# A change to a kernel

A Trainium2 kernel in raw Bass. Each change is traced through the code before it is run; then its result is given, and at the end why.

## The inputs

From the reference program:

~~~python
D_MODEL = 1024
BATCH = 1
SEQ = 512
DEPTH = 1
DEC_BATCH = 1
DEC_SEQ = 512
PAST_LEN = 128
N_HEADS = 8
N_KV_HEADS = 2
Q_GROUP = N_HEADS // N_KV_HEADS
HEAD_DIM = 64
WINDOW = 128
ATTN_BLOCK = 128
ATTN_WIDTH = N_HEADS * HEAD_DIM
KV_WIDTH = N_KV_HEADS * HEAD_DIM
N_FOURIER_GROUPS = 8
FOURIER_GROUP_DIM = 64
FOURIER_WIDTH = N_FOURIER_GROUPS * FOURIER_GROUP_DIM
N_BRANCHES = 2
IN_WIDTH = FOURIER_WIDTH + ATTN_WIDTH + 2 * KV_WIDTH + N_BRANCHES * D_MODEL
PEER_HEADS = 8
PEER_NKEYS = 128
PEER_N_EXPERTS = PEER_NKEYS * PEER_NKEYS
PEER_TOPK = 16
PEER_KEY_DIM = 128
PEER_CHUNK = 128
PLE_DIM = 256
DEEPNORM_ALPHA = (2 * DEPTH) ** 0.25
DEEPNORM_BETA = (8 * DEPTH) ** -0.25
LN_EPS = 1e-5
NEG_INF = -1e30
kernel_name = 'hybrid_fnet_swa_peer_encoder'
_drawn_inputs = setup_inputs
def setup_inputs(seed: int = 0) -> dict:
    key = jax.random.key(seed)
    ks = jax.random.split(key, 24)
    f32 = jnp.float32
    def nrm(k, shape, scale):
        return jax.random.normal(k, shape, f32) * scale
    return {
        'x_prompt': nrm(ks[0], (BATCH, SEQ, D_MODEL), 1.0),
        'x_sample': nrm(ks[1], (DEC_BATCH, DEC_SEQ, D_MODEL), 1.0),
        'p_prompt': nrm(ks[2], (DEPTH, BATCH, SEQ, PLE_DIM), 1.0),
        'p_sample': nrm(ks[3], (DEPTH, DEC_BATCH, DEC_SEQ, PLE_DIM), 1.0),
        'emb_ln_g': 1.0 + nrm(ks[4], (D_MODEL,), 0.02),
        'emb_ln_b': nrm(ks[5], (D_MODEL,), 0.02),
        'w_in': nrm(ks[6], (DEPTH, D_MODEL, IN_WIDTH), D_MODEL ** -0.5),
        'attn_sink': nrm(ks[7], (DEPTH, N_HEADS), 1.0),
        'w_fourier_out': nrm(ks[8], (DEPTH, FOURIER_WIDTH, D_MODEL), FOURIER_WIDTH ** -0.5),
        'w_attn_out': nrm(ks[9], (DEPTH, ATTN_WIDTH, D_MODEL), ATTN_WIDTH ** -0.5),
        'w_out': nrm(ks[10], (DEPTH, D_MODEL, D_MODEL), DEEPNORM_BETA * D_MODEL ** -0.5),
        'ln1_g': 1.0 + nrm(ks[11], (DEPTH, D_MODEL), 0.02),
        'ln1_b': nrm(ks[12], (DEPTH, D_MODEL), 0.02),
        'peer_w_q': nrm(ks[13], (DEPTH, D_MODEL, PEER_HEADS * 2 * PEER_KEY_DIM), D_MODEL ** -0.5),
        'peer_keys': nrm(ks[14], (DEPTH, PEER_HEADS, 2, PEER_NKEYS, PEER_KEY_DIM), PEER_KEY_DIM ** -0.5),
        'peer_u': nrm(ks[15], (DEPTH, PEER_N_EXPERTS, D_MODEL), D_MODEL ** -0.5),
        'peer_v': nrm(ks[16], (DEPTH, PEER_N_EXPERTS, D_MODEL), DEEPNORM_BETA),
        'ple_w_gate': nrm(ks[17], (DEPTH, D_MODEL, D_MODEL), D_MODEL ** -0.5),
        'ple_w_proj': nrm(ks[18], (DEPTH, PLE_DIM, D_MODEL), DEEPNORM_BETA * PLE_DIM ** -0.5),
        'ln2_g': 1.0 + nrm(ks[19], (DEPTH, D_MODEL), 0.02),
        'ln2_b': nrm(ks[20], (DEPTH, D_MODEL), 0.02),
    }
def setup_inputs(seed=0):
    import zlib
    import numpy as np
    out = dict(_drawn_inputs(seed))
    spreads = {}
    factors = {'attn_sink': 6.114, 'ln2_g': 2.835, 'ln2_b': 2.949}
    for name, (base, spread) in spreads.items():
        noise = np.random.default_rng([zlib.crc32(name.encode()), seed]).standard_normal(out[name].shape)
        drawn = base * np.exp(spread * noise) if base else spread * noise
        out[name] = __import__('jax').numpy.asarray(drawn.astype(out[name].dtype))
    for name, factor in factors.items():
        out[name] = (out[name] * factor).astype(out[name].dtype)
    return out
~~~

## The kernel

This version passes the check below. Parts that the changes do not touch are left out, as marked.

~~~python
from contextlib import ExitStack
import concourse.bass as bass
from concourse import mybir
F32 = mybir.dt.float32
F32R = mybir.dt.float32r
U32 = mybir.dt.uint32
ALU = mybir.AluOpType
ACT = mybir.ActivationFunctionType
AX_X = mybir.AxisListType.X
P = 128
SEQS = 2
T = 512
NT = T // P
D = 1024
KD = D // P
HEADS, KV_HEADS, HEAD_DIM = 8, 2, 64
Q_GROUP = HEADS // KV_HEADS
WINDOW = 128
FOURIER = 512
FT = FOURIER // P
GROUP_DIM = 64
PEER_HEADS, NKEYS, TOPK = 8, 128, 16
# ... lines 23 to 25 left out
ALPHA = 2 ** 0.25
LN_EPS = 1e-5
NEG_INF = -1e30
LOWEST = -3.0e38
FQK_TILES = FT + FT + KV_HEADS
V_TILE = FQK_TILES
MERGE_AT = V_TILE + 1
OUT_AT = MERGE_AT + 3 * KD
QUERY_AT = OUT_AT + KD
PLE_AT = QUERY_AT + SIDES
LAYER_TILES = PLE_AT + 2 * (KD // 2 + 1)
# ... lines 37 to 55 stand in the diff
def encoder(nc, x, p_t, weights, u_t, v_rows, keys_t, sink, emb_g, emb_b, ln1_g, ln1_b, ln2_g, ln2_b,
            identity, key_iota, group_dft, token_dft, attn_bias, out):
    ln_params = [(emb_g, emb_b), (ln1_g, ln1_b), (ln2_g, ln2_b)]
    with ExitStack() as ctx:
        def sb(name, shape, dt=F32, scope=ctx):
            return scope.enter_context(nc.sbuf_tensor(name, shape, dt))
        def sem(name):
            return ctx.enter_context(nc.semaphore(name))
# ... lines 64 to 68 left out
        resid = sb("resid", [P, NT, D])
        ln_gb = sb("ln_gb", [P, 2, D])
# ... lines 71 to 73 left out
        xt_hi = sb("xt_hi", [P, KD, T], F32R)
        xt_lo = sb("xt_lo", [P, KD, T], F32R)
        bn = sb("bn", [P, NT, 2, 6])
        mv = sb("mv", [P, NT, 2])
        var_eps = sb("var_eps", [P, NT])
        std = sb("std", [P, NT])
        rstd = sb("rstd", [P, NT])
        with ExitStack() as mix:
            fm_hi = sb("fm_hi", [P, FT, T], F32R, mix)
            fm_lo = sb("fm_lo", [P, FT, T], F32R, mix)
            o_hi = sb("o_hi", [P, FT, T], F32R, mix)
            o_lo = sb("o_lo", [P, FT, T], F32R, mix)
            with ExitStack() as four:
                pq = sb("pq", [P, NT, 2, FOURIER], F32, four)
                dft = sb("dft", [P, 2, NT, T], F32, four)
            m_hi = sb("m_hi", [P, KD, T], F32R, mix)
# ... lines 90 to 96 stand in the diff
                probs_t = sb("probs_t", [P, 3, Q_GROUP * P], F32, att)
                row_max = sb("row_max", [P, 2, Q_GROUP], F32, att)
                neg_max = sb("neg_max", [P, 2, Q_GROUP], F32, att)
                sink_ex = sb("sink_ex", [P, 2, Q_GROUP], F32, att)
# ... lines 101 to 106 left out
        with ExitStack() as route:
# ... lines 108 to 137 left out
            with ExitStack() as spread:
                g_tile = sb("g_tile", [P, NKEYS, P], F32, spread)
                hot_col = sb("hot_col", [P, 2, BATCH, P], F32R, spread)
                hot_row = sb("hot_row", [P, 2, BATCH, P], F32, spread)
                gated_hi = sb("gated_hi", [P, 2, BATCH, P], F32R, spread)
                gated_lo = sb("gated_lo", [P, 2, BATCH, P], F32R, spread)
# ... lines 144 to 152 left out
        ps = ctx.enter_context(nc.psum_tensor("ps", [P, 8, T], F32))
        consts_in, mix_in, keys_in, pt_in = sem("consts_in"), sem("mix_in"), sem("keys_in"), sem("pt_in")
        x_in = [sem(f"x_in{tt}") for tt in range(NT)]
        gb_in = sem("gb_in")
        stored = [sem(f"stored{tt}") for tt in range(NT)]
        w_in = [sem(f"w_in{k}") for k in range(2)]
# ... lines 159 to 167 stand in the diff
        sc_ps, sc_copied, max_made, exp_made, probs_made = (
            sem("sc_ps"), sem("sc_copied"), sem("max_made"), sem("exp_made"), sem("probs_made"))
        pt_ps, pt_copied, o_ps, o_hi_made, o_lo_made = (
# ... lines 171 to 177 stand in the diff
        pt_hi_made, pt_lo_made, sig_p_made, ple_added = (
            sem("pt_hi_made"), sem("pt_lo_made"), sem("sig_p_made"), sem("ple_added"))
        tile_copied, tile_read = sem("tile_copied"), sem("tile_read")
        gate_x_made, gate_e_made, chosen_made = sem("gate_x_made"), sem("gate_e_made"), sem("chosen_made")
        chosen_ps, chosen_copied = sem("chosen_ps"), sem("chosen_copied")
        hot_made = sem("hot_made")
        hot_used = sem("hot_used")
        g_copied = sem("g_copied")
        g_stored = sem("g_stored")
        act_made = sem("act_made")
        act_stored = [sem(f"act_stored{k}") for k in range(2)]
        v_in, act_back, g_back = ([sem(f"{n}{k}") for k in range(2)] for n in ("v_in", "act_back", "g_back"))
        ga_made = sem("ga_made")
        a_hi_made, a_lo_made = sem("a_hi_made"), sem("a_lo_made")
# ... lines 192 to 198 stand in the diff
        def slot_free(m):
            return m + 1
        def made(m):
            return m + 3
# ... lines 203 to 207 left out
        def _(sp):
# ... lines 209 to 232 left out
            def first_pass(s, n, count):
                mu = s * STREAM + LAYER_TILES
                for e in range(count):
                    load_u(s, n + e + 2, (mu + e) % 2)
                    store_act(s, n + e, e % 2)
# ... lines 238 to 254 left out
            for s in range(SEQS):
# ... lines 256 to 275 left out
                load_u(s, 0, (base + LAYER_TILES) % 2)
                load_ln(s, 2)
                load_u(s, 1, (base + LAYER_TILES + 1) % 2)
# ... lines 279 to 286 stand in the diff
                if s + 1 < SEQS:
                    for e in range(2):
                        m = base + STREAM + e
# ... lines 290 to 305 left out
        def _(act):
            act.sem_inc(fqk_copied, 2)
            act.sem_inc(q_copied, 2)
            act.sem_inc(g_copied, 4)
            act.sem_inc(act_made, 2)
            def split_w(m, slot):
# ... lines 312 to 346 stand in the diff
                    for h in range(Q_GROUP):
                        act.activation(probs[:, u % 2, h, 0:w], probs[:, u % 2, h, 0:w], ACT.Exp,
                                       bias=neg_max[:, u % 2, h:h + 1], accum_out=row_sum[:, u % 2, h:h + 1])
                    act.activation(sink_ex[:, u % 2, :], sink_ex[:, u % 2, :], ACT.Exp).then_inc(exp_made, 1)
                def outputs_hi(u):
                    g, blk = u % 2, u // 2
                    act.wait_ge(o_ps, UNITS * s + u + 1)
# ... lines 354 to 364 stand in the diff
                    nk = len(key_tiles(u // 2))
# ... lines 366 to 371 stand in the diff
                        m = base + MERGE_AT + 3 * j
                        for gate in range(2):
                            split_w(6 * i + m + gate + 1, (m + gate + 1) % 2)
                            act.wait_ge(w_used, made(6 * i + m + gate))
# ... lines 376 to 378 left out
                        split_w(6 * i + m + 3, (m + 3) % 2)
                        act.wait_ge(merged_made, s * KD + 2 * i + j + 1)
# ... lines 381 to 388 stand in the diff
                    act.wait_ge(w_used, made(m + n))
                    act.wait_ge(key_ps, SIDES * s + n + j + 1)
                    act.activation(q_t[:, j, :], ps[:, 4 + j, :], ACT.Copy).then_inc(q_copied, 1)
# ... lines 392 to 408 left out
                def first_pass(n, e, last=False):
                    if not last or s + 1 < SEQS:
                        split_w(mu + n + e + 1, (mu + e + 1) % 2)
                    act.wait_ge(w_used, made(mu + n + e))
                    act.wait_ge(act_stored[e % 2], slot_left(e0 + n + e, e % 2))
                    act.activation(act_t[:, e % 2, :], ps[:, e % 2, :], ACT.Gelu).then_inc(act_made, 1)
                def take_tile(tt):
# ... lines 416 to 418 left out
                    act.activation(tile_sc[:], score[:, tt, :, :], ACT.Copy).then_inc(tile_copied, 1)
                def chosen_out(tt):
                    act.wait_ge(chosen_ps, NT * s + tt + 1)
                    act.activation(all_t[:, :, cols_of(tt)], ps[:, 2, 0:3 * P].rearrange("p (a t) -> p a t", a=3), ACT.Copy).then_inc(chosen_copied, 1)
                act.wait_ge(ple_added, 2 * (s + 1))
# ... lines 424 to 432 stand in the diff
                            if tt + 1 < NT:
                                take_tile(tt + 1)
                    act.wait_ge(gate_x_made, NT * s + tt + 1)
                    act.activation(gate_e[:], gate_x[:], ACT.Exp).then_inc(gate_e_made, 1)
                with act.Fori(0, SETTLE_TILES // 2) as i:
                    for e in range(2):
# ... lines 439 to 457 stand in the diff
                first_pass(EXPERT_TILES - 2, 0)
                first_pass(EXPERT_TILES - 2, 1, last=True)
                def second_pass(n, slot):
                    act.wait_ge(v_in[slot], landed(e0 + n, slot))
# ... lines 462 to 470 left out
        def _(pool):
            pool.sem_inc(w_lo_made, 2)
            pool.sem_inc(v_lo_made, 2)
            def split_w(m, slot):
                pool.wait_ge(w_hi_made, m + 1)
                pool.tensor_tensor(w_lo[:, slot, :], w_raw[:, slot, :], w_hi[:, slot, :].bitcast(F32), ALU.subtract).then_inc(w_lo_made, 1)
# ... lines 477 to 479 left out
            for s in range(SEQS):
                first, last = s * STREAM + (1 if s else 0), s * STREAM + STREAM + (1 if s + 1 < SEQS else 0)
# ... lines 482 to 486 left out
                with pool.Fori(0, EXPERT_TILES // 2) as i:
                    for slot in range(2):
                        split_v(2 * i + s * EXPERT_TILES + slot, slot)
        @block.vector
        def _(dve):
# ... lines 492 to 535 stand in the diff
                    at = 0 if blk else P
# ... lines 537 to 543 stand in the diff
                    dve.tensor_reduce(row_max[:, u % 2, :], probs[:, u % 2, :, 0:w], AX_X, ALU.max)
                    dve.drain()
                    sk = sinks[:, Q_GROUP * g:Q_GROUP * g + Q_GROUP]
                    dve.tensor_tensor(row_max[:, u % 2, :], row_max[:, u % 2, :], sk, ALU.max)
                    dve.drain()
                    dve.tensor_scalar(neg_max[:, u % 2, :], row_max[:, u % 2, :], -1.0, None, ALU.mult)
                    dve.tensor_tensor(sink_ex[:, u % 2, :], sk, row_max[:, u % 2, :], ALU.subtract).then_inc(max_made, 1)
                def normalise(u):
                    w = P * len(key_tiles(u // 2))
                    dve.wait_ge(exp_made, UNITS * s + u + 1)
                    dve.tensor_tensor(row_inv[:, u % 2, :], row_sum[:, u % 2, :], sink_ex[:, u % 2, :], ALU.add)
                    dve.drain()
                    dve.reciprocal(row_inv[:, u % 2, :], row_inv[:, u % 2, :])
                    dve.drain()
                    for h in range(Q_GROUP):
                        d = dve.tensor_scalar(probs[:, u % 2, h, 0:w], probs[:, u % 2, h, 0:w], row_inv[:, u % 2, h:h + 1], None, ALU.mult)
                    d.then_inc(probs_made, 1)
                def outputs_lo(u):
                    g, blk = u % 2, u // 2
                    dve.wait_ge(o_hi_made, 2 * (UNITS * s + u + 1))
# ... lines 564 to 578 stand in the diff
                        dve.wait_ge(w_used, made(6 * i + m + 2))
                        dve.wait_ge(sig_made, 2 * KD * s + 4 * i + 2 * j + 2)
                        for gate in range(2):
                            dve.tensor_tensor(gated[:, j, gate, :], ps[:, 4 * j + 2 + gate, :], sig[:, j, gate, :], ALU.mult)
                        dve.drain()
                        dve.tensor_tensor(merged[:, j, :], gated[:, j, 0, :], gated[:, j, 1, :], ALU.add).then_inc(merged_made, 1)
                        dve.wait_ge(m_hi_made, KD * s + 2 * i + j + 1)
# ... lines 586 to 600 stand in the diff
                    dve.wait_ge(key_ps, 2 + SIDES * s + n + j + 1)
                    dve.tensor_copy(score[:, :, bass.ds(n + j, 1), :].rearrange("p t a n -> p t (a n)"),
# ... lines 603 to 685 left out
                with dve.Fori(0, NT * BATCHES // 2) as i:
                    for j in range(2):
                        def spread_out(values):
                            return values.unsqueeze(2).to_broadcast([P, BATCH, P])
                        t0 = 2 * BATCH * i + BATCH * j
# ... lines 691 to 697 left out
                e0 = s * EXPERT_TILES
                def second_pass(n, slot):
                    dve.wait_ge(act_back[slot], landed(e0 + n, slot))
                    dve.wait_ge(g_back[slot], landed(e0 + n, slot))
                    dve.tensor_tensor(ga[:, slot, :], act_in[:, slot, :], g_in[:, slot, :], ALU.mult).then_inc(ga_made, 1)
                    dve.wait_ge(a_hi_made, e0 + n + 1)
                    dve.tensor_tensor(a_lo[:, slot, :], ga[:, slot, :], a_hi[:, slot, :].bitcast(F32), ALU.subtract).then_inc(a_lo_made, 1)
# ... lines 705 to 716 stand in the diff
            pe.sem_inc(key_ps, 2)
            pe.sem_inc(hot_used, 2)
            pe.sem_inc(down_done, 2)
            def three(where, lh, ll, rh, rl, first, last):
# ... lines 721 to 723 left out
            def columns(where, slot, act_hi, act_lo, k0=0, kn=KD):
                for k in range(kn):
                    w = slice((k0 + k) * P, (k0 + k + 1) * P)
                    mm = three(where, w_hi[:, slot, w], w_lo[:, slot, w], act_hi[:, k, :], act_lo[:, k, :], k == 0, k == kn - 1)
                return mm
            def rows(bank, slot, act_hi, act_lo, k0, first, last):
# ... lines 730 to 735 left out
            def turn(use, s):
                for tt in range(NT):
                    pe.wait_ge(ln_done, NT * (3 * (use // 2) + use % 2) + tt + 1)
                    for half in range(2):
                        n = 2 * tt + half
                        if n >= 4:
                            pe.wait_ge(xt_lo_made, 2 * NT * use + n - 3)
                        for k in range(4):
                            mm = pe.transpose(ps[:, n % 4, k * P:(k + 1) * P], resid[:, tt, (4 * half + k) * P:(4 * half + k + 1) * P], ident[:])
                        mm.then_inc(xt_ps, 1)
                pe.wait_ge(xt_lo_made, 2 * NT * (use + 1))
            pe.wait_ge(consts_in, 48)
            for s in range(SEQS):
                base = s * STREAM
# ... lines 750 to 759 left out
                pe.wait_ge(w_lo_made, made(m))
                for tt in range(NT):
                    for k in range(KD):
                        w = slice(k * P, (k + 1) * P)
# ... lines 764 to 787 stand in the diff
                    if u:
# ... lines 789 to 804 stand in the diff
                        pe.wait_ge(pt_copied, UNITS * s + u)
                    for k in range(len(seen)):
# ... lines 807 to 820 stand in the diff
                        pe.wait_ge(m_lo_made, KD * s + 2 * i + j + 1)
                        for gate in range(2):
                            pe.wait_ge(w_lo_made, made(6 * i + m + gate))
                            columns(ps[:, 4 * j + gate, :], (m + gate) % 2, xt_hi, xt_lo).then_inc(w_used, 1)
# ... lines 825 to 867 left out
                e0 = s * EXPERT_TILES
                mu = base + LAYER_TILES
                pe.wait_ge(ple_added, 2 * (s + 1))
                def first_pass(n, e):
                    pe.wait_ge(w_lo_made, made(mu + n + e))
                    pe.wait_ge(act_made, e0 + n + e + 1)
                    columns(ps[:, e % 2, :], (mu + e) % 2, xt_hi, xt_lo).then_inc(w_used, 1)
                def turn_chosen(tt):
# ... lines 876 to 878 left out
                    for k in range(3):
                        mm = pe.transpose(ps[:, 2, cols_of(k)], chosen[:, k, :], ident[:])
# ... lines 881 to 889 stand in the diff
                    for e in range(2):
# ... lines 891 to 910 stand in the diff
                pe.wait_ge(act_made, 2 + e0 + EXPERT_TILES)
                pe.wait_ge(g_copied, 4 + 2 * NT * BATCHES * (s + 1))
                def second_pass(n, slot, first=False, last=False):
                    pe.wait_ge(a_lo_made, e0 + n + 1)
                    pe.wait_ge(v_lo_made, 2 + e0 + n + 1)
                    for o in range(OUTS):
# ... lines 917 to 922 stand in the diff
                with pe.Fori(0, EXPERT_TILES // 2 - 2) as i:
                    for slot in range(2):
                        second_pass(2 * i + 2 + slot, slot)
                second_pass(EXPERT_TILES - 2, 0)
# ... lines 927 to 932 left out
def _weight_stream(np, w_in, w_fo, w_ao, w_out, w_q, w_gate, w_proj):
    q0, k0, v0, g0 = FOURIER, 2 * FOURIER, 2 * FOURIER + KV_HEADS * HEAD_DIM, 2 * FOURIER + 2 * KV_HEADS * HEAD_DIM
    tiles = [_column_tile(np, w_in, np.arange(c * P, (c + 1) * P)) for c in range(2 * FT)]
    for g in range(KV_HEADS):
        head = np.arange(k0 + g * HEAD_DIM, k0 + (g + 1) * HEAD_DIM)
# ... lines 938 to 943 left out
        tiles.append(np.concatenate([_column_tile(np, w_fo, here), _column_tile(np, w_ao, here)], axis=1))
    tiles += [_row_tile(np, w_out, k, half) for half in range(2) for k in range(KD // 2)]
    tiles += [_column_tile(np, w_q, np.arange(n * P, (n + 1) * P)) for n in range(SIDES)]
    for half in range(2):
# ... lines 948 to 953 left out
    norm = 1.0 / np.sqrt(T * GROUP_DIM)
    group_dft = np.zeros((P, 2 * P))
    for b in range(P // GROUP_DIM):
        at = slice(b * GROUP_DIM, (b + 1) * GROUP_DIM)
# ... lines 958 to 994 left out
~~~

## The check

Each version is built for the chip and then run in the instruction-level simulator with its race detector on. The run must end, and the outputs must be finite and agree with the reference within bounds. A version can fail by a data race, a semaphore race, a deadlock, NaN or inf, wrong values, a read of memory that it has not written, or a refusal by the build. The simulator fills memory that was never written with NaN and refuses most reads of bytes that still belong to an earlier tile. The race detector takes semaphore waits and drains, with what follows from them, as order. Queue order serves between TensorE's matmuls and transposes, except in the row-tile case below; on another engine it does not order a compute instruction's write after an earlier compute instruction's read, whatever the distance. It also counts as data races, when nothing orders them, two engines on one PSUM bank and 32-partition quadrant, reads included; two matmuls from different row tiles of one tiling mode into one bank and quadrant; and two Pool instructions in which different Q7 cores both read or both write the same 16 partitions, the cores being counted from each operand's start partition. A wait on an engine's compute instruction covers its earlier compute instructions. Most reads of SBUF or PSUM bytes last written under another tensor's name are refused, padding included.

## Change 1, to the kernel above

~~~diff
--- before.py
+++ after.py
@@ -37,19 +37,22 @@
 EXPERT_TILES = NKEYS
 STREAM = LAYER_TILES + EXPERT_TILES
 OUTS = NT * 2
-CHOICE_TILES = 8
-LOOP_TILES, LOOP_BATCHES = 10, 8
+CHOICE_TILES = 10
+LOOP_TILES = 20
+CHOICE_PAIRS = [(0, CHOICE_TILES // 4), (CHOICE_TILES // 4, CHOICE_TILES // 2)]
 UNITS = NT * KV_HEADS
 BATCH = 8
 BATCHES = P // BATCH
-STEPS = BATCHES // LOOP_BATCHES
 SETTLE_TILES = 4
 SPREAD_AT = NT * CHOICE_TILES + SETTLE_TILES
-LAST_AT = SPREAD_AT + NT * STEPS * LOOP_TILES
-ORDER = ([("tile", e) for e in range(5)]
-         + [("batch", 0), ("tile", 5), ("batch", 1), ("batch", 2), ("tile", 6), ("batch", 3), ("tile", 7),
-            ("batch", 4), ("batch", 5), ("tile", 8), ("batch", 6), ("tile", 9), ("batch", 7)])
-assert len(ORDER) == LOOP_TILES + LOOP_BATCHES
+LAST_AT = SPREAD_AT + NT * LOOP_TILES
+ALONE = 9
+ORDER = [("tile", e) for e in range(ALONE)]
+for at in range(BATCHES):
+    ORDER.append(("batch", at))
+    before, after = (n * (LOOP_TILES - ALONE) // BATCHES for n in (at, at + 1))
+    ORDER += [("tile", ALONE + e) for e in range(before, after)]
+assert len(ORDER) == LOOP_TILES + BATCHES
 assert LAST_AT < EXPERT_TILES and (EXPERT_TILES - LAST_AT) % 2 == 0
 def key_tiles(blk):
     return [b for b in (blk - 1, blk, blk + 1) if 0 <= b < NT]
@@ -90,7 +93,8 @@
             m_lo = sb("m_lo", [P, KD, T], F32R, mix)
             gdft = sb("gdft", [P, 2 * P], F32, mix)
             with ExitStack() as att:
-                fqk = sb("fqk", [P, FQK_TILES, T], F32, att)
+                fqk = sb("fqk", [P, 2 * FT, T], F32, att)
+                k_half = sb("k_half", [P, KV_HEADS, 2, T], F32, att)
                 v_dup = sb("v_dup", [P, NT, KV_HEADS, 2, HEAD_DIM], F32, att)
                 bias = sb("bias", [P, HEADS, 3 * P], F32, att)
                 probs = sb("probs", [P, 2, Q_GROUP, 3 * P], F32, att)
@@ -159,9 +163,10 @@
         w_hi_made = sem("w_hi_made")
         w_lo_made = sem("w_lo_made")
         w_used = sem("w_used")
-        var_made, std_made, ln_done, scaled = sem("var_made"), sem("std_made"), sem("ln_done"), sem("scaled")
+        var_made, std_made, ln_done = sem("var_made"), sem("std_made"), sem("ln_done")
         xt_ps, xt_hi_made, xt_lo_made = sem("xt_ps"), sem("xt_hi_made"), sem("xt_lo_made")
         fqk_copied = sem("fqk_copied")
+        k_zeroed = sem("k_zeroed")
         v_copied = sem("v_copied")
         pq_ps, pq_copied, fm_ps, fm_hi_made, fm_lo_made = (
             sem("pq_ps"), sem("pq_copied"), sem("fm_ps"), sem("fm_hi_made"), sem("fm_lo_made"))
@@ -171,7 +176,6 @@
             sem("pt_ps"), sem("pt_copied"), sem("o_ps"), sem("o_hi_made"), sem("o_lo_made"))
         sig_made, merged_made, m_hi_made = sem("sig_made"), sem("merged_made"), sem("m_hi_made")
         m_lo_made = sem("m_lo_made")
-        mixed = sem("mixed")
         q_copied = sem("q_copied")
         key_ps = sem("key_ps")
         key_copied = sem("key_copied")
@@ -192,7 +196,7 @@
         v_hi_made = sem("v_hi_made")
         v_lo_made = sem("v_lo_made")
         down_done = sem("down_done")
-        outs_added = sem("outs_added")
+        out_ps, outs_added = sem("out_ps"), sem("outs_added")
         block = ctx.enter_context(nc.Block())
         def cols_of(tt):
             return slice(tt * P, (tt + 1) * P)
@@ -279,8 +283,7 @@
                 with sp.Fori(0, SPREAD_AT // 2) as i:
                     first_pass(s, 2 * i, 2)
                 with sp.Fori(0, NT) as tt:
-                    with sp.Fori(0, STEPS) as i:
-                        first_pass(s, SPREAD_AT + STEPS * LOOP_TILES * tt + LOOP_TILES * i, LOOP_TILES)
+                    first_pass(s, SPREAD_AT + LOOP_TILES * tt, LOOP_TILES)
                     store_gates(s, tt)
                 with sp.Fori(0, (EXPERT_TILES - LAST_AT) // 2 - 1) as i:
                     first_pass(s, LAST_AT + 2 * i, 2)
@@ -312,35 +315,49 @@
                 act.wait_ge(w_in[slot], landed(m, slot))
                 act.wait_ge(w_used, slot_free(m))
                 act.activation(w_hi[:, slot, :], w_raw[:, slot, :], ACT.Copy).then_inc(w_hi_made, 1)
-            def norm(use):
-                act.wait_ge(var_made, use + 1)
-                act.activation(std[:], var_eps[:], ACT.Sqrt).then_inc(std_made, 1)
-            def turn(use):
-                for n in range(2 * NT):
+            def deviation(use, tt):
+                act.wait_ge(var_made, NT * use + tt + 1)
+                act.activation(std[:, tt:tt + 1], var_eps[:, tt:tt + 1], ACT.Sqrt).then_inc(std_made, 1)
+            def turn(use, tt):
+                for n in (2 * tt, 2 * tt + 1):
                     act.wait_ge(xt_ps, 2 * NT * use + n + 1)
-                    act.activation(xt_hi[:, 4 * (n % 2):4 * (n % 2) + 4, cols_of(n // 2)],
+                    act.activation(xt_hi[:, 4 * (n % 2):4 * (n % 2) + 4, cols_of(tt)],
                                    ps[:, n % 4, :].rearrange("p (k t) -> p k t", k=4), ACT.Copy).then_inc(xt_hi_made, 1)
+            def norm(use, turns=None):
+                deviation(use, 0)
+                for tt in range(NT):
+                    if tt + 1 < NT:
+                        deviation(use, tt + 1)
+                    if turns is not None and tt:
+                        turn(turns, tt - 1)
+                if turns is not None:
+                    turn(turns, NT - 1)
             for s in range(SEQS):
                 base = s * STREAM
                 if s == 0:
                     split_w(0, 0)
-                norm(3 * s)
-                turn(2 * s)
-                with act.Fori(0, FQK_TILES // 2) as i:
+                norm(3 * s, turns=2 * s)
+                with act.Fori(0, FT) as i:
                     for j in range(2):
                         m = base + j
                         split_w(2 * i + m + 1, (m + 1) % 2)
                         act.wait_ge(w_used, made(2 * i + m))
                         act.activation(fqk[:, bass.ds(2 * i + j, 1), :].rearrange("p a t -> p (a t)"), ps[:, 4 + j, :], ACT.Copy).then_inc(fqk_copied, 1)
+                act.wait_ge(k_zeroed, s + 1)
+                for g in range(KV_HEADS):
+                    m = base + 2 * FT + g
+                    split_w(m + 1, (m + 1) % 2)
+                    act.wait_ge(w_used, made(m))
+                    for odd in range(2):
+                        rows = slice(64 * odd, 64 * odd + 64)
+                        a = act.activation(k_half[rows, g, odd, :], ps[rows, 4 + g, :], ACT.Copy)
+                    a.then_inc(fqk_copied, 1)
                 split_w(base + V_TILE + 1, (base + V_TILE + 1) % 2)
                 for n in range(2 * NT):
                     tt, ch = n // 2, n % 2
                     act.wait_ge(pq_ps, 2 * NT * s + n + 1)
                     act.activation(pq[:, tt, :, 256 * ch:256 * ch + 256].rearrange("p q (c f) -> p c q f", c=2),
-                                   ps[:, n % 4, :].rearrange("p (c q f) -> p c q f", c=2, q=2), ACT.Copy).then_inc(pq_copied, 1)
-                for c in range(FT):
-                    act.wait_ge(fm_ps, FT * s + c + 1)
-                    act.activation(fm_hi[:, c, :], ps[:, 4 + c % 2, :], ACT.Copy).then_inc(fm_hi_made, 1)
+                                   ps[:, 4 + n % 4, :].rearrange("p (c q f) -> p c q f", c=2, q=2), ACT.Copy).then_inc(pq_copied, 1)
                 def exps(u):
                     w = P * len(key_tiles(u // 2))
                     act.wait_ge(max_made, UNITS * s + u + 1)
@@ -354,11 +371,9 @@
                     for half in range(2):
                         rows = slice(64 * half, 64 * half + 64)
                         act.activation(o_hi[rows, 2 * g:2 * g + 2, cols_of(blk)],
-                                       ps[rows, 7, :].rearrange("p (a b q) -> p a b q", a=2, b=2)[:, :, half, :], ACT.Copy).then_inc(o_hi_made, 1)
+                                       ps[rows, 3, :].rearrange("p (a b q) -> p a b q", a=2, b=2)[:, :, half, :], ACT.Copy).then_inc(o_hi_made, 1)
                 exps(0)
                 for u in range(UNITS):
-                    if u + 1 < UNITS:
-                        exps(u + 1)
                     act.wait_ge(pt_ps, UNITS * s + u + 1)
                     if u:
                         act.wait_ge(o_ps, UNITS * s + u)
@@ -366,6 +381,12 @@
                     for k in range(nk):
                         a = act.activation(probs_t[:, k, :], ps[:, 4 + k, :], ACT.Copy)
                     a.then_inc(pt_copied, 1)
+                    if u + 1 < UNITS:
+                        exps(u + 1)
+                    if u % 2:
+                        c = u // 2
+                        act.wait_ge(fm_ps, FT * s + c + 1)
+                        act.activation(fm_hi[:, c, :], ps[:, 7, :], ACT.Copy).then_inc(fm_hi_made, 1)
                     outputs_hi(u)
                 with act.Fori(0, KD // 2) as i:
                     for j in range(2):
@@ -381,8 +402,7 @@
                         act.activation(m_hi[:, bass.ds(2 * i + j, 1), :].rearrange("p a t -> p (a t)"), merged[:, j, :], ACT.Copy).then_inc(m_hi_made, 1)
                 for m in range(base + OUT_AT, base + QUERY_AT):
                     split_w(m + 1, (m + 1) % 2)
-                norm(3 * s + 1)
-                turn(2 * s + 1)
+                norm(3 * s + 1, turns=2 * s + 1)
                 def query(n, j):
                     m = base + QUERY_AT + j
                     split_w(m + 1 + n, (m + 1) % 2)
@@ -424,9 +444,9 @@
                 take_tile(0)
                 for tt in range(NT):
                     for half in range(2):
-                        with act.Fori(0, CHOICE_TILES // 4) as i:
+                        with act.Fori(*CHOICE_PAIRS[half]) as i:
                             for e in range(2):
-                                first_pass(CHOICE_TILES * tt + CHOICE_TILES // 2 * half + 2 * i, e)
+                                first_pass(CHOICE_TILES * tt + 2 * i, e)
                         if half == 0:
                             if tt:
                                 chosen_out(tt - 1)
@@ -439,19 +459,18 @@
                         first_pass(NT * CHOICE_TILES + 2 * i, e)
                 chosen_out(NT - 1)
                 with act.Fori(0, NT) as tt:
-                    with act.Fori(0, STEPS) as i:
-                        n = SPREAD_AT + STEPS * LOOP_TILES * tt + LOOP_TILES * i
-                        for kind, at in ORDER:
-                            if kind == "tile":
-                                first_pass(n, at)
-                                continue
-                            done = NT * BATCHES * s + BATCHES * tt + LOOP_BATCHES * i + at
-                            act.wait_ge(hot_used, 2 + done + 1)
-                            act.wait_ge(g_stored, 16 * (NT * s + tt) + 16)
-                            for half in range(2):
-                                t0 = BATCH * LOOP_BATCHES * i + BATCH * at + 4 * half
-                                act.activation(g_tile[:, :, bass.ds(t0, 4)].rearrange("p i t -> p t i"),
-                                               ps[:, 4 + 2 * (at % 2) + half, :].rearrange("p (t i) -> p t i", t=4), ACT.Copy).then_inc(g_copied, 1)
+                    n = SPREAD_AT + LOOP_TILES * tt
+                    for kind, at in ORDER:
+                        if kind == "tile":
+                            first_pass(n, at)
+                            continue
+                        done = NT * BATCHES * s + BATCHES * tt + at
+                        act.wait_ge(hot_used, 2 + done + 1)
+                        act.wait_ge(g_stored, 16 * (NT * s + tt) + 16)
+                        for half in range(2):
+                            t0 = BATCH * at + 4 * half
+                            act.activation(g_tile[:, :, t0:t0 + 4].rearrange("p i t -> p t i"),
+                                           ps[:, 4 + 2 * (at % 2) + half, :].rearrange("p (t i) -> p t i", t=4), ACT.Copy).then_inc(g_copied, 1)
                 with act.Fori(0, (EXPERT_TILES - LAST_AT) // 2 - 1) as i:
                     for e in range(2):
                         first_pass(LAST_AT + 2 * i, e)
@@ -492,44 +511,55 @@
             dve.sem_inc(m_lo_made, 2)
             dve.sem_inc(key_copied, 2)
             dve.sem_inc(ga_made, 2)
-            def norm(use, s, from_dram):
-                for tt in range(NT):
-                    if from_dram:
-                        dve.wait_ge(x_in[tt], 16 * (s + 1))
-                    for half in range(2):
-                        dve.bn_stats(bn[:, tt, half, :], resid[:, tt, half * T:(half + 1) * T])
+            def statistics(tt, half):
+                dve.bn_stats(bn[:, tt, half, :], resid[:, tt, half * T:(half + 1) * T])
+            def variance(tt):
                 dve.drain()
-                for tt in range(NT):
-                    dve.bn_aggr(mv[:, tt, :], bn[:, tt, :, :].rearrange("p a b -> p (a b)"))
+                dve.bn_aggr(mv[:, tt, :], bn[:, tt, :, :].rearrange("p a b -> p (a b)"))
                 dve.drain()
-                dve.tensor_scalar(var_eps[:], mv[:, :, 1], LN_EPS, None, ALU.add).then_inc(var_made, 1)
-                dve.wait_ge(std_made, use + 1)
-                dve.reciprocal(rstd[:], std[:])
+                dve.tensor_scalar(var_eps[:, tt:tt + 1], mv[:, tt, 1:2], LN_EPS, None, ALU.add).then_inc(var_made, 1)
+            def normalised(use, tt):
+                dve.wait_ge(std_made, NT * use + tt + 1)
+                dve.reciprocal(rstd[:, tt:tt + 1], std[:, tt:tt + 1])
+                dve.wait_ge(gb_in, 32 * (use + 1))
+                there = resid[:, tt, :]
+                dve.scalar_tensor_tensor(out=there, in0=there, scalar=mv[:, tt, 0:1], in1=ln_gb[:, 0, :], op0=ALU.subtract, op1=ALU.mult)
                 dve.drain()
-                dve.wait_ge(gb_in, 32 * (use + 1))
-                for tt in range(NT):
-                    dve.tensor_scalar(resid[:, tt, :], resid[:, tt, :], mv[:, tt, 0:1], rstd[:, tt:tt + 1], ALU.subtract, ALU.mult)
-                    dve.drain()
-                    dve.tensor_tensor(resid[:, tt, :], resid[:, tt, :], ln_gb[:, 0, :], ALU.mult)
-                    dve.drain()
-                    dve.tensor_tensor(resid[:, tt, :], resid[:, tt, :], ln_gb[:, 1, :], ALU.add).then_inc(ln_done, 1)
-            def turn(use):
-                for n in range(2 * NT):
+                dve.scalar_tensor_tensor(out=there, in0=there, scalar=rstd[:, tt:tt + 1], in1=ln_gb[:, 1, :],
+                                         op0=ALU.mult, op1=ALU.add).then_inc(ln_done, 1)
+            def turn(use, tt):
+                for n in (2 * tt, 2 * tt + 1):
                     dve.wait_ge(xt_hi_made, 2 * NT * use + n + 1)
-                    there = (slice(None), slice(4 * (n % 2), 4 * (n % 2) + 4), cols_of(n // 2))
+                    there = (slice(None), slice(4 * (n % 2), 4 * (n % 2) + 4), cols_of(tt))
                     dve.tensor_tensor(xt_lo[there], ps[:, n % 4, :].rearrange("p (k t) -> p k t", k=4),
                                       xt_hi[there].bitcast(F32), ALU.subtract).then_inc(xt_lo_made, 1)
-            dve.wait_ge(consts_in, 48)
+            def norm(use, prepare, turns=None):
+                prepare(0)
+                variance(0)
+                for tt in range(NT):
+                    if tt + 1 < NT:
+                        prepare(tt + 1)
+                        variance(tt + 1)
+                    normalised(use, tt)
+                    if turns is not None and tt:
+                        turn(turns, tt - 1)
+                if turns is not None:
+                    turn(turns, NT - 1)
             for s in range(SEQS):
                 base = s * STREAM
-                norm(3 * s, s, True)
-                turn(2 * s)
+                def input_in(tt):
+                    dve.wait_ge(x_in[tt], 16 * (s + 1))
+                    for half in range(2):
+                        statistics(tt, half)
+                norm(3 * s, input_in, turns=2 * s)
+                dve.wait_ge(consts_in, 48)
+                for g in range(KV_HEADS):
+                    dve.memset(k_half[64:128, g, 0, :], 0.0)
+                    d = dve.memset(k_half[0:64, g, 1, :], 0.0)
+                d.then_inc(k_zeroed, 1)
                 dve.wait_ge(w_used, made(base + V_TILE))
                 for dup in range(2):
                     dve.tensor_copy(v_dup[:, :, :, dup, :], ps[:, 6, :].rearrange("p (t g d) -> p t g d", t=NT, g=KV_HEADS)).then_inc(v_copied, 1)
-                for c in range(FT):
-                    dve.wait_ge(fm_hi_made, FT * s + c + 1)
-                    dve.tensor_tensor(fm_lo[:, c, :], ps[:, 4 + c % 2, :], fm_hi[:, c, :].bitcast(F32), ALU.subtract).then_inc(fm_lo_made, 1)
                 def scores(u):
                     g, blk = u % 2, u // 2
                     w = P * len(key_tiles(blk))
@@ -537,7 +567,7 @@
                     dve.wait_ge(sc_ps, UNITS * s + u + 1)
                     if u >= 2:
                         dve.wait_ge(pt_ps, UNITS * s + u - 1)
-                    dve.scalar_tensor_tensor(out=probs[:, u % 2, :, 0:w], in0=ps[:, 0:4, 0:w], scalar=HEAD_DIM ** -0.5,
+                    dve.scalar_tensor_tensor(out=probs[:, u % 2, :, 0:w], in0=ps[:, 0:3, :].rearrange("p b n -> p (b n)")[:, 0:Q_GROUP * w].rearrange("p (h n) -> p h n", h=Q_GROUP), scalar=HEAD_DIM ** -0.5,
                                              in1=bias[:, Q_GROUP * g:Q_GROUP * g + Q_GROUP, at:at + w],
                                              op0=ALU.mult, op1=ALU.add).then_inc(sc_copied, 1)
                     dve.drain()
@@ -564,15 +594,21 @@
                     for half in range(2):
                         rows = slice(64 * half, 64 * half + 64)
                         dve.tensor_tensor(o_lo[rows, 2 * g:2 * g + 2, cols_of(blk)],
-                                          ps[rows, 7, :].rearrange("p (a b q) -> p a b q", a=2, b=2)[:, :, half, :],
+                                          ps[rows, 3, :].rearrange("p (a b q) -> p a b q", a=2, b=2)[:, :, half, :],
                                           o_hi[rows, 2 * g:2 * g + 2, cols_of(blk)].bitcast(F32), ALU.subtract).then_inc(o_lo_made, 1)
                 dve.wait_ge(mix_in, 48 * (s + 1))
                 scores(0)
                 for u in range(UNITS):
+                    normalise(u)
+                    if u:
+                        outputs_lo(u - 1)
                     if u + 1 < UNITS:
                         scores(u + 1)
-                    normalise(u)
-                    outputs_lo(u)
+                    if u % 2:
+                        c = u // 2
+                        dve.wait_ge(fm_hi_made, FT * s + c + 1)
+                        dve.tensor_tensor(fm_lo[:, c, :], ps[:, 7, :], fm_hi[:, c, :].bitcast(F32), ALU.subtract).then_inc(fm_lo_made, 1)
+                outputs_lo(UNITS - 1)
                 with dve.Fori(0, KD // 2) as i:
                     for j in range(2):
                         m = base + MERGE_AT + 3 * j
@@ -586,15 +622,16 @@
                         there = m_hi[:, bass.ds(2 * i + j, 1), :].rearrange("p a t -> p (a t)")
                         dve.tensor_tensor(m_lo[:, bass.ds(2 * i + j, 1), :].rearrange("p a t -> p (a t)"), merged[:, j, :],
                                           there.bitcast(F32), ALU.subtract).then_inc(m_lo_made, 1)
-                for half in range(2):
-                    dve.wait_ge(w_used, made(base + OUT_AT + 4 * half + 3))
-                    for tt in range(NT):
-                        there = resid[:, tt, half * T:(half + 1) * T]
-                        dve.scalar_tensor_tensor(out=there, in0=there, scalar=ALPHA, in1=ps[:, 4 * half + tt, :],
-                                                 op0=ALU.mult, op1=ALU.add).then_inc(mixed, 1)
-                dve.drain()
-                norm(3 * s + 1, s, False)
-                turn(2 * s + 1)
+                def mixed_in(tt, half):
+                    there = resid[:, tt, half * T:(half + 1) * T]
+                    dve.scalar_tensor_tensor(out=there, in0=there, scalar=ALPHA, in1=ps[:, 4 * half + tt, :], op0=ALU.mult, op1=ALU.add)
+                    dve.drain()
+                    statistics(tt, half)
+                dve.wait_ge(w_used, made(base + OUT_AT + 3))
+                for tt in range(NT):
+                    mixed_in(tt, 0)
+                dve.wait_ge(w_used, made(base + OUT_AT + 7))
+                norm(3 * s + 1, lambda tt: mixed_in(tt, 1), turns=2 * s + 1)
                 for tt in range(NT):
                     dve.tensor_scalar(resid[:, tt, :], resid[:, tt, :], ALPHA, None, ALU.mult)
                 def scores_out(n, j):
@@ -705,12 +742,19 @@
                 with dve.Fori(0, EXPERT_TILES // 2) as i:
                     for slot in range(2):
                         second_pass(2 * i + slot, slot)
-                dve.wait_ge(down_done, 2 + e0 + EXPERT_TILES)
-                for o in range(OUTS):
-                    there = resid[:, o // 2, (o % 2) * T:(o % 2 + 1) * T]
-                    dve.tensor_tensor(there, ps[:, o, :], there, ALU.add).then_inc(outs_added, 1)
-                dve.drain()
-                norm(3 * s + 2, s, False)
+                def experts_in(tt):
+                    for half in range(2):
+                        o = 2 * tt + half
+                        there = resid[:, tt, half * T:(half + 1) * T]
+                        if o < OUTS - 1:
+                            dve.wait_ge(out_ps, (OUTS - 1) * s + o + 1)
+                        else:
+                            dve.wait_ge(down_done, 2 + e0 + EXPERT_TILES)
+                        dve.tensor_tensor(there, ps[:, o, :], there, ALU.add).then_inc(outs_added, 1)
+                    dve.drain()
+                    for half in range(2):
+                        statistics(tt, half)
+                norm(3 * s + 2, experts_in)
         @block.tensor
         def _(pe):
             pe.sem_inc(w_used, 2)
@@ -764,24 +808,6 @@
                         mm = three(ps[:, 6, cols_of(tt)], xt_hi[:, k, cols_of(tt)], xt_lo[:, k, cols_of(tt)],
                                    w_hi[:, m % 2, w], w_lo[:, m % 2, w], k == 0, k == KD - 1)
                 mm.then_inc(w_used, 1)
-                pe.wait_ge(mix_in, 48 * (s + 1))
-                pe.wait_ge(fqk_copied, 2 + FQK_TILES * (s + 1))
-                for n in range(2 * NT):
-                    tt, ch = n // 2, n % 2
-                    if n >= 4:
-                        pe.wait_ge(pq_copied, 2 * NT * s + n - 3)
-                    for c in range(2):
-                        mm = pe.matmul(ps[:, n % 4, c * 2 * P:(c + 1) * 2 * P], fqk[:, 2 * ch + c, cols_of(tt)], gdft[:], start=True, stop=True)
-                    mm.then_inc(pq_ps, 1)
-                pe.wait_ge(pq_copied, 2 * NT * (s + 1))
-                for c in range(FT):
-                    if c >= 2:
-                        pe.wait_ge(fm_lo_made, FT * s + c - 1)
-                    for part_ in range(2):
-                        for tt in range(NT):
-                            mm = pe.matmul(ps[:, 4 + c % 2, :], pq[:, tt, part_, cols_of(c)], dft[:, part_, tt, :],
-                                           start=(part_ == 0 and tt == 0), stop=(part_ == 1 and tt == NT - 1))
-                    mm.then_inc(fm_ps, 1)
                 def scores(u):
                     g, blk = u % 2, u // 2
                     seen = key_tiles(blk)
@@ -789,16 +815,38 @@
                         pe.wait_ge(sc_copied, UNITS * s + u)
                     for h in range(Q_GROUP):
                         head = Q_GROUP * g + h
-                        half = slice(64 * (head % 2), 64 * (head % 2) + 64)
-                        mm = pe.matmul(ps[:, h, 0:P * len(seen)], fqk[half, FT + head // 2, cols_of(blk)],
-                                       fqk[half, 2 * FT + g, seen[0] * P:(seen[-1] + 1) * P], start=True, stop=True)
+                        at, end = h * P * len(seen), (h + 1) * P * len(seen)
+                        key = seen[0] * P
+                        while at < end:
+                            n = min(end, (at // T + 1) * T) - at
+                            mm = pe.matmul(ps[:, at // T, at % T:at % T + n], fqk[:, FT + head // 2, cols_of(blk)],
+                                           k_half[:, g, head % 2, key:key + n], start=True, stop=True)
+                            at, key = at + n, key + n
                     mm.then_inc(sc_ps, 1)
+                def fourier_tokens(c, part):
+                    if c and part == 0:
+                        pe.wait_ge(fm_lo_made, FT * s + c)
+                    for tt in range(NT):
+                        mm = pe.matmul(ps[:, 7, :], pq[:, tt, part, cols_of(c)], dft[:, part, tt, :],
+                                       start=(part == 0 and tt == 0), stop=(part == 1 and tt == NT - 1))
+                    if part:
+                        mm.then_inc(fm_ps, 1)
+                pe.wait_ge(mix_in, 48 * (s + 1))
+                pe.wait_ge(fqk_copied, 2 + FQK_TILES * (s + 1))
+                scores(0)
                 pe.wait_ge(v_copied, 2 * (s + 1))
-                pe.wait_ge(fm_lo_made, FT * (s + 1))
-                scores(0)
+                for n in range(2 * NT):
+                    tt, ch = n // 2, n % 2
+                    if n >= 4:
+                        pe.wait_ge(pq_copied, 2 * NT * s + n - 3)
+                    for c in range(2):
+                        mm = pe.matmul(ps[:, 4 + n % 4, c * 2 * P:(c + 1) * 2 * P], fqk[:, 2 * ch + c, cols_of(tt)], gdft[:], start=True, stop=True)
+                    mm.then_inc(pq_ps, 1)
                 for u in range(UNITS):
                     if u + 1 < UNITS:
                         scores(u + 1)
+                    if u == 0:
+                        pe.wait_ge(pq_copied, 2 * NT * (s + 1))
                     g, seen = u % 2, key_tiles(u // 2)
                     pe.wait_ge(probs_made, UNITS * s + u + 1)
                     if u:
@@ -807,14 +855,16 @@
                         for h in range(Q_GROUP):
                             mm = pe.transpose(ps[:, 4 + k, cols_of(h)], probs[:, u % 2, h, k * P:(k + 1) * P], ident[:])
                     mm.then_inc(pt_ps, 1)
+                    fourier_tokens(u // 2, u % 2)
                     pe.wait_ge(pt_copied, UNITS * s + u + 1)
                     if u:
                         pe.wait_ge(o_lo_made, 2 * (UNITS * s + u))
                     for k, b in enumerate(seen):
-                        mm = pe.matmul(ps[:, 7, :], v_dup[:, b, g, :, :].rearrange("p a d -> p (a d)"), probs_t[:, k, :],
+                        mm = pe.matmul(ps[:, 3, :], v_dup[:, b, g, :, :].rearrange("p a d -> p (a d)"), probs_t[:, k, :],
                                        start=(k == 0), stop=(k == len(seen) - 1))
                     mm.then_inc(o_ps, 1)
                 pe.wait_ge(o_lo_made, 2 * UNITS * (s + 1))
+                pe.wait_ge(fm_lo_made, FT * (s + 1))
                 with pe.Fori(0, KD // 2) as i:
                     for j in range(2):
                         m = base + MERGE_AT + 3 * j
@@ -881,9 +931,9 @@
                     mm.then_inc(chosen_ps, 1)
                 for tt in range(NT):
                     for half in range(2):
-                        with pe.Fori(0, CHOICE_TILES // 4) as i:
+                        with pe.Fori(*CHOICE_PAIRS[half]) as i:
                             for e in range(2):
-                                first_pass(CHOICE_TILES * tt + CHOICE_TILES // 2 * half + 2 * i, e)
+                                first_pass(CHOICE_TILES * tt + 2 * i, e)
                         if half == 0 and tt:
                             turn_chosen(tt - 1)
                 with pe.Fori(0, SETTLE_TILES // 2) as i:
@@ -891,20 +941,19 @@
                         first_pass(NT * CHOICE_TILES + 2 * i, e)
                 turn_chosen(NT - 1)
                 with pe.Fori(0, NT) as tt:
-                    with pe.Fori(0, STEPS) as i:
-                        n = SPREAD_AT + STEPS * LOOP_TILES * tt + LOOP_TILES * i
-                        for kind, at in ORDER:
-                            if kind == "tile":
-                                first_pass(n, at)
-                                continue
-                            done = NT * BATCHES * s + BATCHES * tt + LOOP_BATCHES * i + at
-                            pe.wait_ge(hot_made, done + 1)
-                            pe.wait_ge(g_copied, 2 * done + 2)
-                            for b in range(BATCH):
-                                where = ps[:, 4 + 2 * (at % 2) + b // 4, cols_of(b % 4)]
-                                pe.matmul(where, hot_col[:, at % 2, b, :], gated_hi[:, at % 2, b, :], start=True, stop=False)
-                                mm = pe.matmul(where, hot_col[:, at % 2, b, :], gated_lo[:, at % 2, b, :], start=False, stop=True)
-                            mm.then_inc(hot_used, 1)
+                    n = SPREAD_AT + LOOP_TILES * tt
+                    for kind, at in ORDER:
+                        if kind == "tile":
+                            first_pass(n, at)
+                            continue
+                        done = NT * BATCHES * s + BATCHES * tt + at
+                        pe.wait_ge(hot_made, done + 1)
+                        pe.wait_ge(g_copied, 2 * done + 2)
+                        for b in range(BATCH):
+                            where = ps[:, 4 + 2 * (at % 2) + b // 4, cols_of(b % 4)]
+                            pe.matmul(where, hot_col[:, at % 2, b, :], gated_hi[:, at % 2, b, :], start=True, stop=False)
+                            mm = pe.matmul(where, hot_col[:, at % 2, b, :], gated_lo[:, at % 2, b, :], start=False, stop=True)
+                        mm.then_inc(hot_used, 1)
                 with pe.Fori(0, (EXPERT_TILES - LAST_AT) // 2) as i:
                     for e in range(2):
                         first_pass(LAST_AT + 2 * i, e)
@@ -917,6 +966,8 @@
                         tt, half = o // 2, slice((o % 2) * T, (o % 2 + 1) * T)
                         mm = three(ps[:, o, :], a_hi[:, slot, cols_of(tt)], a_lo[:, slot, cols_of(tt)],
                                    v_hi[:, slot, half], v_lo[:, slot, half], first, last)
+                        if last and o < OUTS - 1:
+                            mm.then_inc(out_ps, 1)
                     mm.then_inc(down_done, 1)
                 second_pass(0, 0, first=True)
                 second_pass(1, 1)
~~~

### Trace

1. Hunks in order.
- Constants: CHOICE_TILES 10, LOOP_TILES 20, CHOICE_PAIRS, ORDER rebuilt, STEPS gone.
- SBUF: `fqk` cut to 8 tiles, `k_half` [P,2,2,T] added.
- Semaphores: `scaled`, `mixed` out; `k_zeroed`, `out_ps` in.
- SP: one `first_pass` of 20 per tt.
- ACT: per-tile `deviation`/`turn`, K copies into `k_half`, pq from banks 4-7, o from bank 3, fm from bank 7, exps moved.
- DVE: per-tile norm, memsets, packed score view, new attention order, `mixed_in`, `experts_in`.
- PE: Fourier blocks moved, packed scores in banks 0-2, AV in bank 3, `out_ps` increments.

2. Tile counts. SPREAD_AT = 4·10+4 = 44. LAST_AT = 44+4·20 = 124, leaving 4, which is even. The pairs (0,2) and (2,5) give local tiles 0-3 and 4-9. For tt=3 the last is 39, and settle takes 40-43. ORDER has 9 lone tiles, then 16 batches with 11 tiles at n·11//16; batch 15 is followed by tile 19. Tiles ascend, 20+16=36. Bases 44, 64, 84, 104 are even, so slot parity `(mu+e)%2` holds.

3. Can the G store stall? SP issues tile 19's store and then `store_gates`. ACT finishes batch 15 before tile 19, so the copies it would need exist. At the next tt, ACT waits `g_stored` after 9 tiles, by which time SP has passed the store. PE waits `g_copied >= 2*done+2`; with 4 preset, that means copies through batch done-2, matching the two bank pairs. No cycle.

4. Space. Att grows by 4 KiB. `fqk` 16384 + `k_half` 8192 + `v_dup` 4096 + `bias` 12288 + `probs` 12288 + `probs_t` 6144 = 59392. fm/o/m come to 65536, `gdft` 1024, `resid` 16384, `ln_gb` 8192, xt 32768, small norm tensors 272: 183568. Three weight buffers of two 4 KiB slots (24576, declarations left out), five row tensors 160 and about 1056 for constants give about 209360, against about 208 KiB. The margin is some 3.6 KB; the unseen declarations leave this inexact, and nothing printed exceeds it.

5. K tiles. The ACT loop runs `Fori(0, FT)`, 8 tiles; then g=0,1 use m = base+8+g, banks 4+g, the old j parity. Increments are 8+2 = FQK_TILES, so PE's `2 + FQK_TILES*(s+1)` is met. Is every byte of `k_half` written? Rows 0-63 odd=0 and 64-127 odd=1 come from ACT; the other two quarters come from the memsets. ACT waits `k_zeroed, s+1` before incrementing `fqk_copied`, so PE inherits the memset order. DVE reaches the memset after `turn(3)`, needing nothing from the K copies. At s=1 the memsets reuse route bytes, after DVE has waited `down_done` for the whole stream and `xt_hi_made`, which cover PE and ACT work there.

6. Score values. A full 128-row contraction uses q of a head pair against K in one half and zero in the other: the unwanted head contributes 0. Packing for w=384: h=1 spans 384-768, split 128 in bank 0 and 256 in bank 1 with key advancing 128; h=2 spans 768-1152, split 256 and 128. h=3 is 1152-1536 in bank 2. For w=256, two banks. Each piece is its own start/stop group; the Trainium skill says `first_mm` clears bits, not data, so bank neighbours survive. The DVE view flattens banks 0-2 and takes 4w columns: same order.

7. Bank handover before attention. `scores(0)` writes banks 0-1 after `turn` waited all `xt_lo_made`. Channel passes write banks 4-7: 4 and 5 freed by `fqk_copied`, 6 by `v_copied` (two per sequence), reuse at n>=4 by `pq_copied` n-3. Before the u=0 transposes, PE waits `pq_copied, 2*NT*(s+1)`, freeing 4-7.

8. Attention cycle by hand.
u=0: DVE scores(0), ACT exps(0), DVE normalise(0); PE scores(1) after sc_copied 1, transposes, tokens(0,0), pt_copied 1, AV(0) in bank 3. ACT copies, then exps(1) needs DVE scores(1), which follows normalise(0).
u=1: normalise(1), then outputs_lo(0) on o_hi_made 2, supplied by outputs_hi(0). PE tokens(0,1) raises fm_ps to 1, then waits o_lo_made 2: supplied. DVE scores(2) has pt_ps 1 and sc_ps 3 (PE issued it at the trip's top). ACT exps(2), fm_hi(0), outputs_hi(1); DVE fm_lo(0).
u=2: PE tokens(1,0) waits fm_lo_made 1, which has no dependence on u=2.
u=7: no further scores; fm_lo(3) and outputs_lo(7) close. PE then waits o_lo_made 16 and fm_lo_made 4. No deadlock.

9. Races there. Bank 7: ACT then DVE through `fm_hi_made`, PE back through `fm_lo_made`. Bank 3: ACT, DVE through `o_hi_made`, PE through `o_lo_made`. `probs[u%2]` is rewritten after pt_ps of u-2. `neg_max` and `sink_ex` two units back are covered by `exp_made` and the drains, `row_sum` by `max_made`. `pq`/`dft` share bytes with `m_hi`/`m_lo`, and are now read until u=7; the first m write waits `merged_made`, which follows `w_used` from PE matmuls issued after all tokens. Closed. Bank 4-6 copies are guarded by `pt_copied`.

10. Norm. (x-mean)·g, then ·rstd + b, is the same function. `variance` drains before and after `bn_aggr`; the drain between the two fused instructions also covers `rstd`. Does the in-place write meet an unfinished `bn_stats` read? `variance(tt)` drains first. `std`/`var_eps` columns are disjoint per tt and exchanged by count NT·use+tt+1. ACT runs deviation(2) before turn(0), and DVE asks turn(0) only after normalised(1): consistent. The ALPHA multiply after use 1 follows a wait on the last `xt_hi_made`, which implies the transposes and `ln_done`. DVE needs no constants before the moved `consts_in`.

11. `mixed_in`: half 0 reads banks 0-3 while PE fills 4-7; PE turn writes 0-3 only after ln_done, behind every half-0 read. Each add is drained before statistics. The removed `mixed` has no wait in the printed code.

12. `experts_in`: bank o is read after out_ps 7s+o+1 while PE works on later banks; o=7 waits `down_done` 2+e0+128. Increments number 7 per sequence, only with `last`. The call with last=True is in left-out lines; the down_done target is unchanged. Statistics follow a drain.

13. Weighing: no fault established. The riskiest new access is the later reading of `pq`/`dft` under `m_hi`/`m_lo`, closed by the `merged_made` chain and the PE wait on `fm_lo_made`. Residual doubt is the unseen SP load waits and the SBUF margin of step 4. A pass is forecast.

Verdict before the run: it passes the check (chance of passing: 83 in 100).

### Result

The version passed the check.

## Why change 1 passed

A near version failed with a data race:

~~~text
PsumBankConflict: PSUM bank conflict (core 0): PE WRITE(ps) and the earlier PE WRITE(ps) both use PSUM bank 0, partitions 0-31, and nothing orders them: the earlier instruction is PE instruction #369 and engine PE is only synchronized with PE instructions through #272. PSUM collision: two Tensor Engine matmuls from different row tiles (stationary operands at SBUF partitions 0 and 64, tiling mode 64x128) write the same PSUM bank quadrant (partitions 0-127 and 0-127) without ordering. The PE array runs different row tiles of one tiling mode concurrently; on trn2 this is NRT error 1004 (PSUM_COLLISION) at 4 or more fp32 columns per matmul and silently wrong sums at 1-2 columns.
[cut]
~~~

From that version to this one (the hunks that bear on the fault; 2 others are left out):

~~~diff
--- before.py
+++ after.py
@@ -94,5 +94,6 @@
             gdft = sb("gdft", [P, 2 * P], F32, mix)
             with ExitStack() as att:
-                fqk = sb("fqk", [P, FQK_TILES, T], F32, att)
+                fqk = sb("fqk", [P, 2 * FT, T], F32, att)
+                k_half = sb("k_half", [P, KV_HEADS, 2, T], F32, att)
                 v_dup = sb("v_dup", [P, NT, KV_HEADS, 2, HEAD_DIM], F32, att)
                 bias = sb("bias", [P, HEADS, 3 * P], F32, att)
@@ -342,4 +344,13 @@
                         act.wait_ge(w_used, made(2 * i + m))
                         act.activation(fqk[:, bass.ds(2 * i + j, 1), :].rearrange("p a t -> p (a t)"), ps[:, 4 + j, :], ACT.Copy).then_inc(fqk_copied, 1)
+                act.wait_ge(k_zeroed, s + 1)
+                for g in range(KV_HEADS):
+                    m = base + 2 * FT + g
+                    split_w(m + 1, (m + 1) % 2)
+                    act.wait_ge(w_used, made(m))
+                    for odd in range(2):
+                        rows = slice(64 * odd, 64 * odd + 64)
+                        a = act.activation(k_half[rows, g, odd, :], ps[rows, 4 + g, :], ACT.Copy)
+                    a.then_inc(fqk_copied, 1)
                 split_w(base + V_TILE + 1, (base + V_TILE + 1) % 2)
                 for n in range(2 * NT):
@@ -543,4 +554,8 @@
                 norm(3 * s, input_in, turns=2 * s)
                 dve.wait_ge(consts_in, 48)
+                for g in range(KV_HEADS):
+                    dve.memset(k_half[64:128, g, 0, :], 0.0)
+                    d = dve.memset(k_half[0:64, g, 1, :], 0.0)
+                d.then_inc(k_zeroed, 1)
                 dve.wait_ge(w_used, made(base + V_TILE))
                 for dup in range(2):
@@ -801,11 +816,10 @@
                     for h in range(Q_GROUP):
                         head = Q_GROUP * g + h
-                        half = slice(64 * (head % 2), 64 * (head % 2) + 64)
                         at, end = h * P * len(seen), (h + 1) * P * len(seen)
                         key = seen[0] * P
                         while at < end:
                             n = min(end, (at // T + 1) * T) - at
-                            mm = pe.matmul(ps[:, at // T, at % T:at % T + n], fqk[half, FT + head // 2, cols_of(blk)],
-                                           fqk[half, 2 * FT + g, key:key + n], start=True, stop=True)
+                            mm = pe.matmul(ps[:, at // T, at % T:at % T + n], fqk[:, FT + head // 2, cols_of(blk)],
+                                           k_half[:, g, head % 2, key:key + n], start=True, stop=True)
                             at, key = at + n, key + n
                     mm.then_inc(sc_ps, 1)
~~~

The easiest place to break is the packed score matmul. With `at, end = h * P * len(seen), (h + 1) * P * len(seen)`, neighbouring heads share a bank: in unit 0 (w = 256), heads 0 and 1 both land in bank 0. In the near version the operands were `fqk[half, ...]` on both sides, so even heads contracted partitions 0-63 and odd heads 64-127. Those are two row tiles, issued with no wait between them. Its message names exactly this: "stationary operands at SBUF partitions 0 and 64, tiling mode 64x128", bank 0. The pair is likely heads 0 and 1 of a unit.

The deciding rule is in the message and in the Trainium skill's PSUM page: different row tiles may not access one bank at the same time, and TensorE queue order does not help.

The kernel before the change also used half-height operands, but `ps[:, h, 0:P * len(seen)]` gave each head its own bank.

This version contracts all 128 rows: `fqk[:, FT + head // 2, ...]` against `k_half[:, g, head % 2, key:key + n]`. Every score matmul then uses the same full-height tile, so queue order serves. The memsets zero the unwanted half, ordered before PE by `act.wait_ge(k_zeroed, s + 1)`.

On a chip. No chip run of this version is shown, and a pass in the simulator leaves that open.

The trace in hindsight. The forecast was right. Step 6 came closest: it saw the full 128-row contraction against zeros, but only as a question of values and `has_written` bits. It never asked whether two heads packed in one bank come from different row tiles, which is what the near version's run shows. Step 5 closed the writing of `k_half` and its order.

Step 4's total rested on left-out declarations, as it said; the pass settles that the build finds room. Steps 3 and 12 leaned on left-out store code and the unseen `last=True` call; the pass shows no stall or missing increment there in the simulator. Step 13 ranked `pq`/`dft` as the riskiest access and missed the row tiles.

To carry over. When half-height matmul outputs that had a bank each are packed into shared banks, check the start partition and height of every operand: matmuls from different row tiles of one tiling mode into one bank and quadrant need a wait or an explicit drain between them, unless they are given a bank each or, as here, one common full-height tile.
